# Adaptive-norm block with sparse attention, state-space mixer and gated feed-forward layer

A Trainium2 kernel in Tile, and a series of changes to it. Each change is traced through the code, then its result is given.

The kernel streams weight blocks through `wp`, splits each job's block into a high part `wh` and a low part `wl`, and multiplies them with `mm3` against activations that are split in the same way. A list of jobs drives everything: `run_jobs` processes the weight entries two jobs ahead, traces a job's matmuls, evacuates PSUM accumulators through the `deferred` queue, and advances generators that carry attention and the state-space scan in steps. `add_parts` starts the `w_s` products while the `ada1` modulation is still arriving, so the slices `h[:, k]` are written part by part between jobs. Pool tiles get their slots and semaphores from the framework, which orders accesses by the order in which the code traces them. The attention scratch in `flatpart` is cut by hand out of one tile, so there the order of tracing alone decides which value a read returns.

## The inputs

The reference program's inputs, by name, type and shape:

~~~text
x: float32 [1, 256, 2048]
c: float32 [1, 2048]
w_ada: float32 [1, 2048, 12288]
b_ada: float32 [1, 12288]
norm1_g: float32 [1, 2048]
w_in: float32 [1, 2048, 15248]
cq_norm_g: float32 [1, 512]
ckv_norm_g: float32 [1, 256]
kidx_norm_g: float32 [1, 64]
kidx_norm_b: float32 [1, 64]
w_uq: float32 [1, 512, 2048]
w_iq: float32 [1, 512, 1024]
w_uk: float32 [1, 256, 2048]
w_uv: float32 [1, 256, 2048]
rel_bias: float32 [32, 16]
conv_w: float32 [1, 4, 6144]
conv_b: float32 [1, 6144]
dt_bias: float32 [1, 64]
a_log: float32 [1, 64]
d_skip: float32 [1, 64]
ssm_norm_g: float32 [1, 4096]
w_proj_a: float32 [1, 2048, 2048]
w_proj_b: float32 [1, 4096, 2048]
w_out: float32 [1, 2048, 2048]
norm2_g: float32 [1, 2048]
w_gate: float32 [1, 2048, 5632]
w_up: float32 [1, 2048, 5632]
w_down: float32 [1, 5632, 2048]
final_g: float32 [2048]
~~~

## The kernel

This version passes the check below. Parts that the changes do not touch are left out, as marked.

~~~python
from collections import deque
from contextlib import ExitStack
import concourse.bass as bass
import concourse.tile as tile
from concourse import mybir
from concourse._compat import with_exitstack
from concourse.masks import make_identity
F32 = mybir.dt.float32
F32R = mybir.dt.float32r
AF = mybir.ActivationFunctionType
ALU = mybir.AluOpType
PSUM = bass.MemoryType.PSUM
DRAM = bass.MemoryType.DRAM
P = 128
NACC = 4
NSA = 6
LEAD = 5
PRIO = 400
PRIO2 = 400
RELU = 1
ORD = 1
AHEAD = 2
PAIRPS = 1
BG = (2, 6, 6, 24, 6)
ADAF = 10
DDP = 0
BGG = 1
EV0 = 1
EV1 = 0
SPOOL = 0
TILEW = True
PARTS = (2, 2, 4, 4, 4)
NS = 40
L = 256
D = 2048
KT = D // P
NH = 16
FF = 5632
FT = FF // P
EPS = 1e-6
NEG = -1e30
LOW = -2e38
GONE = -3e38
C_C, C_N1, C_BADA, C_CQ, C_CKV, C_CW, C_CB, C_SSM, C_N2, C_FIN = 0, 16, 32, 128, 132, 134, 326, 374, 406, 422
NCOLS = 438
@with_exitstack
# ... lines 47 to 68 left out
):
    nc = tc.nc
    act, dve, pool, pe = nc.scalar, nc.vector, nc.gpsimd, nc.tensor
    def open_pool(stack, name, bufs=1, space=None):
        kw = {} if space is None else {"space": space}
        if TILEW and name in ("pa1", "pa2", "pb1", "pb2", "pc", "pf"):
            kw["reuse_waits"] = "tile"
        return stack.enter_context(tc.tile_pool(name=name, bufs=bufs, **kw))
    cst = open_pool(ctx, "cst")
    wp = open_pool(ctx, "wp", 3)
    hp = open_pool(ctx, "hp")
    tmp = open_pool(ctx, "tmp", 2)
    psa = open_pool(ctx, "psa", NACC, PSUM)
    pss = open_pool(ctx, "pss", 8 - NACC, PSUM)
    dr = open_pool(ctx, "dr", 1, DRAM)
    bgp = open_pool(ctx, "bgp")
    stmx = ExitStack()
    mxp = open_pool(stmx, "mxp")
    def ps_side(name):
        return pss.tile([P, 512], F32, tag="ps", name=name)
# ... lines 89 to 94 left out
    def load_to(n):
        while state["loaded"] < min(n, len(entries)):
            e = state["loaded"]
            if e < LEAD:
                raw = part[:, 8 * e : 8 * e + 8].rearrange("p a b -> p (a b)")
            else:
                raw = wp.tile([P, 2048], F32, tag="raw", name=f"raw{e}")
            src = entries[e][0]
            nc.sync.dma_start(raw[:, : src.shape[1]], src)
            raws[e] = raw
            state["loaded"] += 1
    def process_to(n):
        while state["done"] <= n:
            e = state["done"]
            load_to(e + (8 if e < LEAD else 3))
            entries[e][1](raws.pop(e))
            state["done"] += 1
    def advance():
        for _ in range(len(gens)):
            g = gens.popleft()
            try:
                next(g)
                gens.append(g)
            except StopIteration:
                pass
        if serial:
            try:
                next(serial[0])
            except StopIteration:
                serial.popleft()
    def drain():
        while gens or serial:
            advance()
    class Job:
        def __init__(self, src, fn, pre=None, ticks=1, on_pool=False):
            self.on_pool = on_pool
            self.fn, self.pre, self.ticks = fn, pre, ticks
            self.entry = len(entries)
            entries.append((src, self.split))
        def split(self, raw):
            self.wh = wp.tile([P, 16, P], F32R, tag="wh", name=f"wh{self.entry}")
            self.wl = wp.tile([P, 16, P], F32R, tag="wl", name=f"wl{self.entry}")
            whf = self.wh.rearrange("p a b -> p (a b)")
            wlf = self.wl.rearrange("p a b -> p (a b)")
            act.activation(whf, raw, AF.Copy)
            eng = pool if self.on_pool else dve
            eng.tensor_tensor(wlf, raw, whf.bitcast(F32), op=ALU.subtract)
    jobs = []
    def flush():
        while deferred:
            deferred.popleft()[1]()
    def run_jobs():
        for i, job in enumerate(jobs):
            if ORD:
                flush()
            if ORD == 2:
                for _ in range(job.ticks):
                    advance()
            process_to(jobs[min(i + AHEAD, len(jobs) - 1)].entry)
            if job.pre:
                job.pre()
            state["job"] = i
            job.fn(job.wh, job.wl)
            while deferred and deferred[0][0] < i:
                deferred.popleft()[1]()
            if ORD < 2:
                for _ in range(job.ticks):
                    advance()
    def mm3(acc, wh, wl, rhs, first, last):
        pe.matmul(acc, wh, rhs, start=first, stop=last)
        pe.matmul(acc[:, :L], wl, rhs[:, :L], start=False, stop=last, skip_group_check=True)
    accs = {}
    def product_jobs(key, srcs, order, rhs, post, pre=None, ticks=1, pref=None):
        count, seen = {}, {}
        for m, _ in order:
            count[m] = count.get(m, 0) + 1
        def body(part):
            def fn(wh, wl):
                for t, (m, k) in enumerate(part):
                    n = seen.get(m, 0)
                    if n == 0:
                        if pref:
                            pref(m)
                        while deferred and len(deferred) + len(accs) >= NACC:
                            deferred.popleft()[1]()
                        accs[key, m] = psa.tile([P, 512], F32, tag="acc", name=f"acc_{key}_{m}")
                    acc = accs[key, m]
                    mm3(acc, wh[:, t], wl[:, t], rhs(k), n == 0, n == count[m] - 1)
                    seen[m] = n + 1
                    if n == count[m] - 1:
                        del accs[key, m]
                        deferred.append((state["job"], lambda m=m, acc=acc: post(m, acc)))
            return fn
        for g, src in enumerate(srcs):
            jobs.append(Job(src, body(order[16 * g : 16 * g + 16]), pre if g == 0 else None, ticks))
    def evac(acc, dst):
        lo = tmp.tile([P, L], F32, tag="ev", name="ev", bufs=3)
        act.activation(lo, acc[:, L:], AF.Copy)
        dve.tensor_tensor(dst, acc[:, :L], lo, op=ALU.add)
    def split_act(val, hl):
        act.activation(hl[:, :L], val, AF.Copy)
        dve.tensor_tensor(hl[:, L:], val, hl[:, :L].bitcast(F32), op=ALU.subtract)
    cc = cst.tile([P, NCOLS], F32, name="cc")
    nc.sync.dma_start(cc, cols)
    rw = mxp.tile([P, L], F32, name="rw")
    nc.sync.dma_start(rw, rows.partition_broadcast(P))
    dsk = mxp.tile([P, 32], F32, name="dsk")
# ... lines 202 to 204 left out
    ident = cst.tile([P, P], F32, name="ident")
    make_identity(nc, ident)
    ones = cst.tile([P, P], F32, name="ones")
    pool.memset(ones, 1.0)
    tri = mxp.tile([P, P], F32, name="tri")
    pool.affine_select(tri, ones, [[1, P]], ALU.is_ge, 0.0, base=0, channel_multiplier=-1)
    eps = cst.tile([P, 1], F32, name="eps")
    pool.memset(eps, EPS)
    cact = cst.tile([P, 16], F32, name="cact")
    a1 = cst.tile([P, 16], F32, name="a1")
    s1 = cst.tile([P, 16], F32, name="s1")
    mods = cst.tile([P, 4, 16], F32, name="mods")
    a2 = cst.tile([P, 16], F32, name="a2")
    dt = mxp.tile([P, 2, 64], F32, name="dt")
    acs = mxp.tile([P, 2, 64], F32, name="acs")
    dend = mxp.tile([P, 64], F32, name="dend")
    ctmp = cst.tile([P, 16], F32, name="ctmp")
# ... lines 222 to 225 left out
    d_z = dr.tile([32, P, L], F32, name="d_z")
    d_sa = dr.tile([16, P, L], F32, name="d_sa")
    d_x1 = dr.tile([16, P, L], F32, name="d_x1")
    d_sga = dr.tile([16, P, L], F32, name="d_sga")
    d_sgb = dr.tile([16, P, L], F32, name="d_sgb")
    d_acs = dr.tile([64, L], F32, name="d_acs")
    d_rb = dr.tile([16, 384], F32, name="d_rb")
    d_tz = dr.tile([16, P, 384], F32, name="d_tz")
    def inv_rms(dst, ps, n):
        act.activation(dst, ps, AF.Sqrt, bias=eps[: dst.shape[0]], scale=1.0 / n)
        dve.reciprocal(dst, dst)
    def rms_rows(sums, n, name):
        ps = ps_side(name)
        for c in range(2):
            for i, s in enumerate(sums):
                pe.matmul(
                    ps[:, c : c + 1], s[:, c * P : c * P + P], ones[:, 0:1], start=(i == 0), stop=(i == len(sums) - 1)
                )
        r = tmp.tile([P, 2], F32, tag="rcol", name="rcol")
        inv_rms(r, ps[:, 0:2], n)
        ps = ps_side(name + "b")
        for c in range(2):
            pe.matmul(
                ps[:, c * P : c * P + P], r[:, c : c + 1].to_broadcast([P, P]), ident, start=True, stop=True
            )
        return ps[:, :L]
    h = hp.tile([P, KT, 512], F32R, tag="h", name="h")
    A = {}
    sta, sts, st0 = ExitStack(), ExitStack(), ExitStack()
    pa = open_pool(sta, "pa")
    A["kv"] = pa.tile([P, 2, 512], F32R, name="kvs")
    A["cq"] = pa.tile([P, 4, 512], F32R, name="cqs")
    A["sc"] = pa.tile([P, 384], F32, name="sc")
    pS = open_pool(sts, "ps_part")
    part = pS.tile([P, NS, L], F32, name="part")
    p0 = open_pool(st0, "p0")
    xs0 = p0.tile([P, KT, L], F32, name="xs0")
    for q in range(4):
        nc.sync.dma_start(xs0[:, 4 * q : 4 * q + 4], x[4 * q : 4 * q + 4].rearrange("k p t -> p k t"))
    def norm1():
        r0 = p0.tile([P, L], F32, name="r0")
        ps = ps_side("n1")
        for k in range(KT):
            sq = p0.tile([P, L], F32, tag="sq", name="sq", bufs=2)
            act.activation(sq, xs0[:, k], AF.Square)
            pe.matmul(ps[:, :L], ones, sq, start=(k == 0), stop=(k == KT - 1))
        inv_rms(r0, ps[:, :L], D)
        return r0
    r0 = norm1()
    def ada1_entries(k0, n):
        w = 256 * n
        per = 2048 // w
        off = 16 * P * 256 * k0
        res = []
        def fn_for(a, b):
            def fn(raw):
                if a == 0:
                    state["acc"] = p0.tile([P, 256 * max(PARTS)], F32, tag="aacc", name=f"aacc{k0}", bufs=2)
                acc = state["acc"][:, :w]
                for k in range(a, b):
                    r = raw[:, w * (k - a) : w * (k - a) + w]
                    if k == 0:
                        dve.tensor_scalar(acc, r, cact[:, 0:1], None, op0=ALU.mult)
                    else:
                        dve.scalar_tensor_tensor(acc, r, cact[:, k : k + 1], acc, op0=ALU.mult, op1=ALU.add)
                if b == KT:
                    with tc.high_priority(PRIO):
                        finish(acc)
            return fn
        def finish(acc):
            for j, m in ((0, n),):
                ps = ps_side(f"ada{k0}_{j}")
                for b in range(j, j + m):
                    for i in range(2):
                        a = acc[:, (n * i + b) * P : (n * i + b + 1) * P]
                        c = i * n + b - j
                        pe.matmul(ps[:, c : c + 1], a, ones[:, 0:1], start=True, stop=True)
                o = k0 + j
                sl = slice(o, o + m)
                dve.tensor_tensor(s1[:, sl], ps[:, 0:m], cc[:, C_BADA + o : C_BADA + o + m], op=ALU.add)
                dve.tensor_tensor(
                    a1[:, sl], ps[:, n : n + m], cc[:, C_BADA + 16 + o : C_BADA + 16 + o + m], op=ALU.add
                )
                dve.scalar_tensor_tensor(
                    a1[:, sl], a1[:, sl], 1.0, cc[:, C_N1 + o : C_N1 + o + m], op0=ALU.add, op1=ALU.mult
                )
            for k in range(k0, k0 + n):
                val = p0.tile([P, L], F32, tag="hval", name="hval", bufs=4)
                dve.scalar_tensor_tensor(val, xs0[:, k], a1[:, k : k + 1], r0, op0=ALU.mult, op1=ALU.mult)
                act.activation(h[:, k, :L], val, AF.Identity, bias=s1[:, k : k + 1])
                dve.scalar_tensor_tensor(
                    h[:, k, L:], val, s1[:, k : k + 1], h[:, k, :L].bitcast(F32), op0=ALU.add, op1=ALU.subtract
                )
            if k0 + n == KT:
                st0.close()
                open_a1()
        for a in range(0, KT, per):
            b = min(a + per, KT)
            src = ada1[off + P * w * a : off + P * w * b].rearrange("(p f) -> p f", p=P)
            res.append((src, fn_for(a, b)))
        return res
    def ada2_entry(v, half, g):
        def fn(raw):
            if g == 0:
                state["acc2"] = bgp.tile([P, 1024], F32, tag="acc2", name=f"acc2_{v}_{half}")
            a = state["acc2"]
            for j in range(2):
                k = 2 * g + j
                r = raw[:, 1024 * j : 1024 * j + 1024]
                if k == 0:
                    dve.tensor_scalar(a, r, cact[:, 0:1], None, op0=ALU.mult)
                else:
                    dve.scalar_tensor_tensor(a, r, cact[:, k : k + 1], a, op0=ALU.mult, op1=ALU.add)
            if g == 7:
                ps = ps_side(f"ada2_{v}_{half}")
                for b in range(8):
                    pe.matmul(ps[:, b : b + 1], a[:, b * P : b * P + P], ones[:, 0:1], start=True, stop=True)
                o = C_BADA + 16 * (v + 2) + 8 * half
                s = slice(8 * half, 8 * half + 8)
                dve.tensor_tensor(mods[:, v, s], ps[:, 0:8], cc[:, o : o + 8], op=ALU.add)
                if v == 2:
                    o = C_N2 + 8 * half
                    dve.scalar_tensor_tensor(a2[:, s], mods[:, 2, s], 1.0, cc[:, o : o + 8], op0=ALU.add, op1=ALU.mult)
                if v in (0, 3):
                    dve.tensor_scalar(mods[:, v, s], mods[:, v, s], 0.5, None, op0=ALU.mult)
        entries.append((ada2[16 * v + 8 * half + g], fn))
    bg = deque()
    def add_bg(n=1):
        for _ in range(n):
            if bg:
                ada2_entry(*bg.popleft())
    hr = lambda k: h[:, k]
    def full(key, src, post, **kw):
        product_jobs(key, [src], [(0, k) for k in range(KT)], hr, lambda m, acc: post(acc), **kw)
    sta1, sta2 = ExitStack(), ExitStack()
    flatpart = part.rearrange("p a b -> p (a b)")
    slots = {"q": (0, 512), "k": (1024, 512), "v": (2048, 512), "t1": (3072, 512)}
    slots.update({"bm": (4096, 384), "lg": (5632, 384), "pT": (7168, 384)})
    turn = {}
    def att_tile(tag):
        a, n = slots[tag]
        i = turn[tag] = turn.get(tag, -1) + 1
        a += n * (i % (4 if n == 384 else 2))
        return flatpart[:, a : a + n]
    def open_a1():
        p1 = A["t"] = open_pool(sta1, "pa1", 2)
        A["qi"] = p1.tile([P, 8, L], F32, name="qi", bufs=1)
        A["kT"] = p1.tile([P, L], F32, name="kT", bufs=1)
        A["wi"] = p1.tile([P, 2, 16], F32, name="wi", bufs=1)
        A["kd"], A["wi0"], A["lat"] = part[:, 0], part[:, 1], part[:, 2:8]
    def open_a2():
        drain()
        sta1.close()
        A["t"] = open_pool(sta2, "pa2", 2)
        A["o"] = A["t"].tile([P, 16, 512], F32R, name="o", bufs=1)
    def bias_gen():
        pa = A["t"]
        oh = pa.tile([32, 384], F32, tag="oh", name="oh", bufs=1)
        rb = pa.tile([32, 16], F32, tag="rb", name="rb", bufs=1)
# ... lines 385 to 389 left out
        rs = pa.tile([16, 384], F32, tag="rs", name="rs", bufs=1)
# ... lines 391 to 395 left out
    def kd_gen():
# ... lines 397 to 401 left out
        tk = t.tile([P, 4, P], F32, tag="tk", name="tk", bufs=1)
# ... lines 403 to 405 left out
        st = t.tile([P, 2, 6], F32, tag="st", name="st", bufs=1)
        mv = t.tile([P, 2, 2], F32, tag="mv", name="mv", bufs=1)
# ... lines 408 to 413 left out
        v = t.tile([P, 2, 64], F32, tag="spv", name="spv", bufs=1)
        e = t.tile([P, 2, 64], F32, tag="spe", name="spe", bufs=1)
        u = t.tile([P, 2, 64], F32, tag="spu", name="spu", bufs=1)
        w = t.tile([P, 2, 64], F32, tag="spw", name="spw", bufs=1)
# ... lines 418 to 436 left out
        na = t.tile([P, 64], F32, tag="na", name="na", bufs=1)
        act.activation(na, rw[:, 192:256], AF.Exp)
        yield
        da = t.tile([P, 2, 64], F32, tag="da", name="da", bufs=1)
# ... lines 441 to 450 left out
        at = t.tile([64, L], F32, tag="at", name="at", bufs=1)
# ... lines 452 to 456 left out
    def norm_gen():
        t = A["t"]
        lat = A["lat"]
        sq = t.tile([P, 6, L], F32, tag="lsq", name="lsq", bufs=1)
# ... lines 461 to 467 left out
        rr = t.tile([P, 2, L], F32, tag="lrr", name="lrr", bufs=1)
# ... lines 469 to 471 left out
        ri = t.tile([P, 2, 1], F32, tag="ri", name="ri", bufs=1)
# ... lines 473 to 483 left out
        kn = t.tile([P, 2, P], F32, tag="kn", name="kn", bufs=1)
# ... lines 485 to 496 left out
    def index_gen():
        t = A["t"]
        sc, kT, wi = A["sc"], A["kT"], A["wi"]
        for hd in range(NH):
# ... lines 501 to 505 left out
            rl = t.tile([P, 384], F32, tag="rl", name="rl")
# ... lines 507 to 519 left out
        for r in range(8):
            for b, s in ((0, slice(0, 128)), (1, slice(128, 384))):
                m8 = t.tile([P, 8], F32, tag=f"m8{b}", name="m8")
# ... lines 523 to 529 left out
    def add_part(r, k0, n):
        def post(m, acc):
            lo = tmp.tile([P, L], F32, tag="ev", name="ev", bufs=3)
            act.activation(lo, acc[:, L:], AF.Copy)
            v = part[:, m]
            if r == 0 and EV0:
                act.activation(v, acc[:, :L], AF.Copy)
                pool.tensor_tensor(v, v, lo, op=ALU.add)
                return
            if r == 0:
                dve.tensor_tensor(v, acc[:, :L], lo, op=ALU.add)
                return
            pool.tensor_tensor(v, v, lo, op=ALU.add)
            if EV1 and m % EV1 == 0:
                hi = tmp.tile([P, L], F32, tag="ev", name="evh", bufs=3)
                act.activation(hi, acc[:, :L], AF.Copy)
                pool.tensor_tensor(v, v, hi, op=ALU.add)
            else:
                dve.tensor_tensor(v, acc[:, :L], v, op=ALU.add)
            if r < len(PARTS) - 1:
                return
            if m == 1:
                gens.append(bias_gen())
                gens.append(kd_gen())
            elif m == 7:
                gens.append(norm_gen())
            elif m >= 8:
                act.activation(v, v, AF.Tanh, scale=0.5)
                if m % 4 == 3:
                    d, i = (d_sga, m - 11) if m < 24 else (d_sgb, m - 27)
                    nc.sync.dma_start(d[i : i + 4].rearrange("m p t -> p m t"), part[:, m - 3 : m + 1])
        return [(m, k) for m in range(NS) for k in range(k0, k0 + n)], post
    def add_parts():
# ... lines 563 to 572 left out
        def body(tiles):
            def fn(wh, wl):
                for t, (r, m, k, post, n) in enumerate(tiles):
                    c = seen.get((r, m), 0)
                    if c == 0:
                        while deferred and len(deferred) + len(accs) >= NSA:
                            deferred.popleft()[1]()
                        i = state["sacc"] = state.get("sacc", -1) + 1
                        if i % NSA < NACC:
                            accs[r, m] = psa.tile([P, 512], F32, tag="acc", name=f"acc_s{r}_{m}")
                        else:
                            accs[r, m] = pss.tile([P, 512], F32, tag="ps", name=f"acc_s{r}_{m}")
                    acc = accs[r, m]
                    mm3(acc, wh[:, t], wl[:, t], h[:, k], c == 0, c == n - 1)
                    seen[r, m] = c + 1
                    if c == n - 1:
                        del accs[r, m]
                        deferred.append((state["job"], lambda m=m, acc=acc, post=post: post(m, acc)))
            return fn
        entries.extend(adas[0])
        for g in range(len(flat) // 16):
            jobs.append(Job(w_s[g], body(flat[16 * g : 16 * g + 16]), on_pool=SPOOL and g % SPOOL == SPOOL - 1))
            for r in range(len(PARTS) - 1):
                a = starts[r] // 16
                b = a + max(1, (starts[r + 1] - starts[r]) // 16 * ADAF // 10)
                if a <= g < b:
                    q = adas[r + 1]
                    entries.extend(q[len(q) * (g - a) // (b - a) : len(q) * (g - a + 1) // (b - a)])
    def add_iq():
        def post(m, acc):
            evac(acc, A["qi"][:, m])
        product_jobs(
            "iq", [w_iq[0], w_iq[1]], [(m, k) for m in range(8) for k in range(4)], lambda k: A["cq"][:, k], post
        )
    def add_z(j, ticks=1):
        def post(acc):
            z = tmp.tile([P, L], F32, tag="zv", name="zv")
            th = tmp.tile([P, L], F32, tag="zt", name="zt")
            evac(acc, z)
            act.activation(th, z, AF.Tanh, scale=0.5)
            dve.scalar_tensor_tensor(th, th, 1.0, z, op0=ALU.add, op1=ALU.mult)
            nc.sync.dma_start(d_z[j], th)
        full(f"z{j}", w_z[j], post, ticks=ticks)
    QS = 128.0 ** -0.5
    def head_gen(hd, q, k, v, t1):
        t = A["t"]
        o = A["o"][:, hd]
        i = hd % 2
        ps = ps_side(f"lg{hd}")
        pe.matmul(ps[:, 0:128], q[:, i, 0:128], k[:, i, 0:128], start=True, stop=True)
        pe.matmul(ps[:, 128:384], q[:, i, 128:256], k[:, i], start=True, stop=True)
        bm = att_tile("bm")
        sc = A["sc"]
        pool.tensor_tensor(bm[:, 0:128], t1[:, i, 128:256], sc[:, 0:128], op=ALU.add)
        pool.tensor_tensor(bm[:, 128:384], t1[:, i], sc[:, 128:384], op=ALU.add)
        yield
        lg = att_tile("lg")
        mx = t.tile([P, 4], F32, tag="mx", name="mx")
        for b, s in ((0, slice(0, 128)), (1, slice(128, 384))):
            dve.tensor_tensor_reduce(lg[:, s], ps[:, s], bm[:, s], 1.0, GONE, ALU.add, ALU.max, mx[:, b : b + 1])
        dve.tensor_scalar(mx[:, 0:2], mx[:, 0:2], -1.0, None, op0=ALU.mult)
        for b, s in ((0, slice(0, 128)), (1, slice(128, 384))):
            act.activation(lg[:, s], lg[:, s], AF.Exp, bias=mx[:, b : b + 1], accum_out=mx[:, 2 + b : 3 + b])
        yield
        dve.reciprocal(mx[:, 2:4], mx[:, 2:4])
        for b, s in ((0, slice(0, 128)), (1, slice(128, 384))):
            dve.tensor_scalar(lg[:, s], lg[:, s], mx[:, 2 + b : 3 + b], None, op0=ALU.mult)
        yield
        ps = ps_side(f"pT{hd}")
        for b in range(3):
            pe.transpose(ps[:, b * P : b * P + P], lg[:, b * P : b * P + P], ident)
        pT = att_tile("pT")
        act.activation(pT, ps[:, :384], AF.Copy)
        yield
        ps = ps_side(f"av{hd}")
        pe.matmul(ps[:, 0:128], v[:, 0, i * P : i * P + P], pT[:, 0:128], start=True, stop=True)
        pe.matmul(ps[:, 128:256], v[:, 0, i * P : i * P + P], pT[:, 128:256], start=True, stop=False)
        pe.matmul(ps[:, 128:256], v[:, 1, i * P : i * P + P], pT[:, 256:384], start=False, stop=True)
        yield
        split_act(ps[:, :L], o)
    def add_pair(j):
        def fn(wh, wl):
            flush()
            t = A["t"]
            kv, cq = A["kv"], A["cq"]
            q = att_tile("q").rearrange("p (a b) -> p a b", a=2)
            k = att_tile("k").rearrange("p (a b) -> p a b", a=2)
            v = att_tile("v").rearrange("p (a b) -> p a b", a=2)
            t1 = att_tile("t1").rearrange("p (a b) -> p a b", a=2)
            s = d_tz[2 * j : 2 * j + 2]
            nc.sync.dma_start(t1, bass.AP(s.tensor, s.offset + 127, [[383, P], [P * 384, 2], [1, L]]))
            for i in range(2):
                if i and PAIRPS:
                    acc = ps_side("acc_q")
                else:
                    acc = psa.tile([P, 512], F32, tag="acc", name="acc_q")
                for c in range(4):
                    mm3(acc, wh[:, 4 * i + c], wl[:, 4 * i + c], cq[:, c], c == 0, c == 3)
                lo = tmp.tile([P, L], F32, tag="ev", name="ev", bufs=3)
                act.activation(lo, acc[:, L:], AF.Copy, scale=QS)
                dve.scalar_tensor_tensor(q[:, i], acc[:, :L], QS, lo, op0=ALU.mult, op1=ALU.add)
            for i in range(2):
                if i and PAIRPS:
                    acc = ps_side("acc_k")
                else:
                    acc = psa.tile([P, 512], F32, tag="acc", name="acc_k")
                for c in range(2):
                    mm3(acc, wh[:, 8 + 2 * i + c], wl[:, 8 + 2 * i + c], kv[:, c], c == 0, c == 1)
                evac(acc, k[:, i])
            acc = psa.tile([P, 512], F32, tag="acc", name="acc_v")
            whv = wh.rearrange("p a b -> p (a b)")
            wlv = wl.rearrange("p a b -> p (a b)")
            for s in range(2):
                a = acc[:, s * L : s * L + L]
                for c in range(2):
                    vh = whv[:, 1536 + c * L : 1536 + c * L + L]
                    vl = wlv[:, 1536 + c * L : 1536 + c * L + L]
                    khi = kv[:, c, s * P : s * P + P]
                    klo = kv[:, c, L + s * P : L + s * P + P]
                    pe.matmul(a, khi, vh, start=(c == 0), stop=False)
                    pe.matmul(a, khi, vl, start=False, stop=False)
                    pe.matmul(a, klo, vh, start=False, stop=(c == 1))
            act.activation(v.rearrange("p a b -> p (a b)"), acc, AF.Copy)
            for i in range(2):
                gens.append(head_gen(2 * j + i, q, k, v, t1))
        jobs.append(Job(w_att[j], fn, ticks=2))
    def add_pa(m, pre=None):
        def post(_, acc):
            sa = tmp.tile([P, L], F32, tag="zt", name="sa")
            evac(acc, sa)
            dve.scalar_tensor_tensor(sa, A.pop(("sga", m)), 1.0, sa, op0=ALU.add, op1=ALU.mult)
            nc.sync.dma_start(d_sa[m], sa)
        def pref(_):
            sg = A["sga", m] = tmp.tile([P, L], F32, tag="zv", name="sgar")
            nc.sync.dma_start(sg, d_sga[m])
        product_jobs(f"pa{m}", [w_pa[m]], [(m, k) for k in range(KT)], lambda k: A["o"][:, k], post, pre=pre, pref=pref)
    stb = ExitStack()
    stb2 = ExitStack()
    B = {}
    def open_b():
        drain()
        flush()
        sta2.close()
# ... lines 716 to 718 left out
        B["pb"] = B["p"].tile([P, 16, L], F32, name="pbacc")
# ... lines 720 to 722 left out
        B["u"] = [t.tile([P, 3 + L], F32, name=f"u{i}") for i in range(2)]
        for u in B["u"]:
            pool.memset(u[:, 0:3], 0.0)
    def conv_post(g, i):
        j = 4 * g + i if i < 4 else (32 + g if i == 4 else 40 + g)
        def post(acc):
            t = B["t"]
            u = B["u"][i % 2]
            if i == 0:
                while len(serial) > 1:
                    advance()
                B["xc"] = t.tile([P, 4, L], F32, tag="xc", name="xc", bufs=2)
                B["bc"] = t.tile([P, 2, L], F32, tag="bc", name="bc", bufs=1)
                B["ar"] = t.tile([P, 8, L], F32, tag="ar", name="ar", bufs=1)
                nc.sync.dma_start(B["ar"], d_acs[8 * g : 8 * g + 8].partition_broadcast(P))
            evac(acc, u[:, 3:])
            c = t.tile([P, L], F32, tag="cv", name="cv", bufs=2)
            th = t.tile([P, L], F32, tag="ct", name="ct", bufs=1)
            w = lambda k: cc[:, C_CW + 48 * k + j : C_CW + 48 * k + j + 1]
            act.activation(c, u[:, 3:], AF.Identity, scale=w(3), bias=cc[:, C_CB + j : C_CB + j + 1])
            for k in range(3):
                dve.scalar_tensor_tensor(c, u[:, k : k + L], w(k), c, op0=ALU.mult, op1=ALU.add)
            act.activation(th, c, AF.Tanh)
            dst = B["xc"][:, i] if i < 4 else B["bc"][:, i - 4]
            dve.scalar_tensor_tensor(dst, th, 1.0, c, op0=ALU.add, op1=ALU.mult)
            if i == 5:
                serial.append(ssd_gen(g, B["xc"], B["bc"], B["ar"]))
        return post
    def ssd_gen(g, xc, bc, ar):
# ... lines 752 to 758 left out
        for c in range(2):
            s = slice(c * P, c * P + P)
            pe.matmul(pcb[:, s], bc[:, 0, s], bc[:, 1, s], start=True, stop=True)
        pe.transpose(pcb[:, 256:384], bc[:, 0, 0:P], ident)
        cbm = t.tile([P, 2, P], F32, tag="cbm", name="cbm", bufs=1)
        bt = t.tile([P, P], F32, tag="bt", name="bt", bufs=1)
        xd = t.tile([P, 2, 512], F32, tag="xd", name="xd", bufs=1)
        cd = t.tile([P, 8, P], F32, tag="cd", name="cd", bufs=1)
        act.activation(cd, ar[:, :, 128:256], AF.Exp)
        yield
        dd = ar
        for i in range(8):
            for c in range(2):
                a = acs[:, c, 8 * g + i : 8 * g + i + 1]
                s = dd[:, i, c * P : c * P + P]
                if RELU:
                    act.activation(s, s, AF.Relu, bias=a, scale=-1.0)
                    continue
                (pool if c and DDP else dve).tensor_scalar(s, s, a, a, op0=ALU.min, op1=ALU.subtract)
        ddf = dd.rearrange("p a b -> p (a b)")
        act.activation(ddf, ddf, AF.Exp, scale=-1.0 if RELU else 1.0)
        yield
        for c in range(2):
            dve.tensor_tensor(
# ... lines 783 to 787 left out
        dve.tensor_tensor(cbm, pcb[:, :L].rearrange("p (c t) -> p c t", c=2), tri[:, None, :].to_broadcast([P, 2, P]), op=ALU.mult)
        act.activation(bt, pcb[:, 256:384], AF.Copy)
        xe = t.tile([P, 512], F32, tag="xe", name="xe", bufs=1)
        pool.tensor_tensor(
            xe.rearrange("p (h q) -> p h q", h=8),
            xd[:, 0].rearrange("p (h q) -> p h q", h=8),
# ... lines 794 to 804 left out
        st = t.tile([P, 512], F32, tag="xe", name="sta", bufs=1)
        act.activation(st, pst, AF.Copy)
        yield
        sqa = t.tile([P, L], F32, tag="ysqa", name="ysqa", bufs=1)
        def load_z(j):
            z = t.tile([P, L], F32, tag="zr", name="zr", bufs=2)
            nc.sync.dma_start(z, d_z[4 * g + j])
            return z
        def finish(j, py, z):
            y = xc[:, j]
            dve.scalar_tensor_tensor(y, y, dsk[:, 4 * g + j : 4 * g + j + 1], py[:, :L], op0=ALU.mult, op1=ALU.add)
            pool.tensor_tensor(y, y, z, op=ALU.mult)
            sq = sqa if j == 0 else tmp.tile([P, L], F32, tag="zt", name="ysq")
            act.activation(sq, y, AF.Square, scale=0.5)
            if j:
                pool.tensor_tensor(sqa, sqa, sq, op=ALU.add)
# ... lines 821 to 840 left out
        y = B["y"][g] = B["p"].tile([P, 4, 512], F32R, tag="y", name="y", bufs=4)
# ... lines 842 to 850 left out
    ssm_half = mxp.tile([P, 32], F32, name="ssm_half")
    dve.tensor_scalar(ssm_half, cc[:, C_SSM : C_SSM + 32], 0.5, None, op0=ALU.mult)
    def add_conv(g, i, pre=None):
        full(f"cv{g}_{i}", w_ssm[6 * g + i], conv_post(g, i), pre=pre, ticks=3 if g < 3 else 2)
    def add_pb(q, mp, pre=None, ticks=1):
        def post(m, acc):
            lo = tmp.tile([P, L], F32, tag="ev", name="ev", bufs=3)
            act.activation(lo, acc[:, L:], AF.Copy)
            pb = B["pb"][:, m]
            if q == 0:
                dve.tensor_tensor(pb, acc[:, :L], lo, op=ALU.add)
                return
            pool.tensor_tensor(pb, pb, lo, op=ALU.add)
            dve.tensor_tensor(pb, acc[:, :L], pb, op=ALU.add)
            if q == 3:
                merge(m, pb)
        def rhs(k):
            g = 2 * q + k // 4
            while g not in B["done"]:
                advance()
            return B["y"][g][:, k % 4]
# ... lines 872 to 874 left out
    def open_c():
        drain()
        stb2.close()
        Cc["p"] = open_pool(stb, "pc")
        Cc["mg"] = Cc["p"].tile([P, 16, 512], F32R, name="mg")
        Cc["sgb"] = {}
    def merge_load(m):
        sg = tmp.tile([P, L], F32, tag="zv", name="sgr")
        sa = tmp.tile([P, L], F32, tag="zt", name="sar")
        nc.sync.dma_start(sg, d_sgb[m])
        nc.sync.dma_start(sa, d_sa[m])
        Cc["ld", m] = sg, sa
    def merge(m, pb):
        sg, sa = Cc.pop(("ld", m))
        dve.scalar_tensor_tensor(pb, sg, 1.0, pb, op0=ALU.add, op1=ALU.mult)
        pool.tensor_tensor(pb, pb, sa, op=ALU.add)
        split_act(pb, Cc["mg"][:, m])
        Cc["done"] = m
    def sum_squares(pool_, val, first, last, key):
        if first:
            act.activation(ctmp[:, 0:1], eps, AF.Sqrt)
        sq = tmp.tile([P, L], F32, tag="zv", name="sqs")
        act.activation(sq, val, AF.Square)
        if last:
            key["last"] = sq
        elif first:
            key["acc"] = pool_.tile([P, L], F32, tag="ssq", name="ssq") if pool_ else key["x2"][:, 16]
            pool.tensor_copy(key["acc"], sq)
        else:
            pool.tensor_tensor(key["acc"], key["acc"], sq, op=ALU.add)
    def add_out(m):
        def rhs(k):
            if k > Cc["done"]:
                flush()
            return Cc["mg"][:, k]
        def pref(_):
            if m == 0:
                Cc["x1"] = B["pb"]
            nc.sync.dma_start(Cc["x1"][:, m], x[m])
        def post(_, acc):
            x1 = Cc["x1"][:, m]
            dve.scalar_tensor_tensor(x1, acc[:, L:], mods[:, 0, m : m + 1], x1, op0=ALU.mult, op1=ALU.add)
            dve.scalar_tensor_tensor(x1, acc[:, :L], mods[:, 0, m : m + 1], x1, op0=ALU.mult, op1=ALU.add)
            nc.sync.dma_start(d_x1[m], x1)
            sum_squares(Cc["p"], x1, m == 0, m == 15, Cc)
        product_jobs(f"out{m}", [w_out[m]], [(m, k) for k in range(KT)], rhs, post, pref=pref)
    Fd = {}
    stf = ExitStack()
    def norm2():
        with tc.high_priority(PRIO2):
            flush()
            drain()
            r = rms_rows([Cc["acc"], Cc["last"]], D, "n2")
            norm2_rest(r)
    def norm2_rest(r):
        h2 = Fd["h2"] = hp.tile([P, KT, 512], F32R, tag="h", name="h2")
        for k in range(KT):
            val = Cc["x1"][:, k]
            dve.scalar_tensor_tensor(val, val, a2[:, k : k + 1], r, op0=ALU.mult, op1=ALU.mult)
            act.activation(h2[:, k, :L], val, AF.Identity, bias=mods[:, 1, k : k + 1])
            dve.scalar_tensor_tensor(
                h2[:, k, L:], val, mods[:, 1, k : k + 1], h2[:, k, :L].bitcast(F32), op0=ALU.add, op1=ALU.subtract
            )
        stb.close()
        stmx.close()
        Fd["p"] = open_pool(stf, "pf")
        Fd["act"] = Fd["p"].tile([P, FT, 512], F32R, name="ffact")
    NK = 3
    def gu_post(m, acc):
        i = m // 2
        if m % 2 == 0:
            Fd["g"] = tmp.tile([P, L], F32, tag="zv", name="gv")
# ... lines 947 to 949 left out
        u = tmp.tile([P, L], F32, tag="zt", name="uv")
        th = tmp.tile([P, L], F32, tag="ev", name="th", bufs=3)
# ... lines 952 to 956 left out
    def add_gu_first():
        order = [(m, k) for k in range(KT) for m in range(2 * NK)]
        def body(tiles):
            def fn(wh, wl):
                for t, (m, k) in enumerate(tiles):
                    if k == 0:
                        kw = dict(tag="acc") if m < NACC else dict(tag="ps")
                        accs["g", m] = (psa if m < NACC else pss).tile([P, 512], F32, name=f"acc_g{m}", **kw)
                    mm3(accs["g", m], wh[:, t], wl[:, t], Fd["h2"][:, k], k == 0, k == KT - 1)
                    if k == KT - 1:
                        acc = accs.pop(("g", m))
                        deferred.append((state["job"], lambda m=m, acc=acc: gu_post(m, acc)))
            return fn
        for g in range(2 * NK):
            jobs.append(Job(w_gu[g], body(order[16 * g : 16 * g + 16]), norm2 if g == 0 else None))
    def add_gu(i):
        product_jobs(
            f"gu{i}", [w_gu[2 * i], w_gu[2 * i + 1]], [(2 * i + m, k) for m in range(2) for k in range(KT)],
            lambda k: Fd["h2"][:, k], gu_post,
        )
    def add_down():
        def pref(m):
            if m == 0:
                Fd["x2"] = hp.tile([P, 32, L], F32, tag="h", name="x2")
            nc.sync.dma_start(Fd["x2"][:, m], d_x1[m])
        def post(m, acc):
            x2 = Fd["x2"][:, m]
            dve.scalar_tensor_tensor(x2, acc[:, L:], mods[:, 3, m : m + 1], x2, op0=ALU.mult, op1=ALU.add)
            dve.scalar_tensor_tensor(x2, acc[:, :L], mods[:, 3, m : m + 1], x2, op0=ALU.mult, op1=ALU.add)
            sum_squares(None, x2, m == 0, m == 15, Fd)
            act.activation(x2, x2, AF.Copy, scale=cc[:, C_FIN + m : C_FIN + m + 1])
        product_jobs(
            "dn", [w_dn[g] for g in range(44)], [(m, k) for m in range(16) for k in range(FT)],
            lambda k: Fd["act"][:, k], post, pref=pref,
        )
    bg_last = deque((3, half, g) for half in range(2) for g in range(8))
    bg.extend((v, half, g) for v in (0, 2, 1) for half in range(2) for g in range(8))
    zs = iter(range(32))
    add_parts()
    add_iq()
    class Spread:
        def __init__(self, jobs_, n):
            self.jobs, self.n, self.i = jobs_, n, 0
        def __call__(self):
            a, b = self.n * self.i // self.jobs, self.n * (self.i + 1) // self.jobs
            add_bg(b - a)
            self.i += 1
    sp = Spread(8, BG[0])
    for i in range(8):
        add_z(next(zs))
        sp()
    first_pair = len(jobs)
    sp = Spread(20, BG[1])
    for j in range(8):
        add_pair(j)
        sp()
        add_z(next(zs), ticks=2)
        sp()
    for _ in range(4):
        add_z(next(zs))
        sp()
    sp = Spread(16, BG[2])
    for m in range(16):
        add_pa(m, pre=drain if m == 0 else None)
        sp()
    pbs = iter([(q, mp) for q in range(4) for mp in range(8)])
    nz = 20
    sp = Spread(48, BG[3])
    for g in range(8):
        for i in range(6):
            add_conv(g, i, pre=open_b if g == 0 and i == 0 else None)
            sp()
            if i % 2:
# ... lines 1030 to 1051 left out
    add_down()
    def hook(job, fn):
        old = job.pre
        def pre():
            if old:
                old()
            fn()
        job.pre = pre
    hook(jobs[NS], lambda: (flush(), drain()))
    hook(jobs[NS + 2], lambda: (flush(), gens.append(index_gen())))
    hook(jobs[first_pair], open_a2)
    run_jobs()
    flush()
    drain()
    rp = rms_rows([Fd["acc"], Fd["last"]], D, "nf")
    r = Fd["x2"][:, 17]
    act.activation(r, rp, AF.Copy)
    for i, (a, b) in enumerate(((0, 1), (1, 4), (4, 7), (11, 16), (7, 10), (10, 11))):
        eng = pool if a == 11 else dve
        v = Fd["x2"][:, a:b]
        eng.tensor_tensor(v, v, r[:, None, :].to_broadcast([P, b - a, L]), op=ALU.mult)
        (nc.scalar if i % 2 else nc.sync).dma_start(out[a:b].rearrange("m p t -> p m t"), v)
# ... lines 1074 to 1079 left out
    def tiles(w):
        k, m = w.shape
        return w.reshape(k // P, P, m // P, P).transpose(2, 1, 0, 3).reshape(m // P, P, -1)
# ... lines 1083 to 1150 left out
_INS = [
# ... lines 1152 to 1154 left out
def kernel(**inputs):
# ... lines 1156 to 1161 left out
    for name in _INS:
        a = packed[name]
        arrays[f"in_{name}_dram"] = a
        args.append(nc.dram_tensor(f"in_{name}_dram", a.shape, mybir.dt.from_np(a.dtype), kind="ExternalInput").ap())
    args.append(nc.dram_tensor("out_0_dram", (16, P, L), F32, kind="ExternalOutput").ap())
# ... lines 1167 to 1172 left out
~~~

## The check

Each version is built for the chip and then run in the instruction-level simulator with its race detector on. The run must end, and the outputs must be finite and agree with the reference within bounds. A version can fail by a data race (a PSUM bank conflict among them), a semaphore race, a deadlock, NaN or inf, wrong values, a read of memory that it has not written, or a refusal by the build. The simulator fills memory that was never written with NaN and refuses most reads of bytes that still belong to an earlier tile. Tile gives a tile its slot at its first write; tiles of one tag take their slots in the order in which the code first writes them, while other ready work may be reordered; a deadlock over slots is found when the kernel is built.

## Change 1, to the kernel above

~~~diff
--- before.py
+++ after.py
@@ -594,7 +594,7 @@
             jobs.append(Job(w_s[g], body(flat[16 * g : 16 * g + 16]), on_pool=SPOOL and g % SPOOL == SPOOL - 1))
             for r in range(len(PARTS) - 1):
                 a = starts[r] // 16
-                b = a + max(1, (starts[r + 1] - starts[r]) // 16 * ADAF // 10)
+                b = a + ADAF
                 if a <= g < b:
                     q = adas[r + 1]
                     entries.extend(q[len(q) * (g - a) // (b - a) : len(q) * (g - a + 1) // (b - a)])
~~~

The change makes the window of `w_s` jobs over which each later part's `ada1` entries are queued a fixed `ADAF` jobs, in place of a length derived from `starts`. Two things are to be checked: whether `state["acc"]` still names a part's own accumulator at each of that part's entries, and whether `finish` writes every slice `h[:, k]` before the first `mm3` that reads it.

A part of n slices has 40·n tiles, so `PARTS = (2, 2, 4, 4, 4)` starts the parts at jobs 0, 5, 10, 20 and 30. With `b = a + ADAF`, part 1's four entries land behind jobs 2, 4, 7 and 9. Part 2's window is jobs 5 to 14, and its first entry lands behind job 6. There `if a == 0:` rebinds `state["acc"]`, so part 1's last two entries accumulate into part 2's tile. That fault would show only as wrong values in the finished output.

Job 5 opens part 1, and its first tile reads `h[:, 2]`. Before `job.fn`, `process_to` reaches job 7's own entry, so it covers only what was queued behind jobs 0 to 6: two of part 1's four entries. `finish` runs in the fourth, in job 8's turn. Part 0's `finish` has written `h[:, 0]` and `h[:, 1]`, but nothing has written `h[:, 2]`. No earlier write exists to order `mm3(acc, wh[:, t], wl[:, t], h[:, k], c == 0, c == n - 1)` behind, so the tensor engine reads never-written bytes of `h`, which ends the run before any output is compared.

Verdict: it reads memory that it has not written, or goes out of bounds.

Result: the version read memory that it had not written, or went out of bounds.

~~~text
RuntimeError: Attempt to read data for sbuf tensor h_120 (id: 22) accessed memory that's uninitialized
~~~

## Change 2, to the kernel above

~~~diff
--- before.py
+++ after.py
@@ -289,28 +289,20 @@
                     else:
                         dve.scalar_tensor_tensor(acc, r, cact[:, k : k + 1], acc, op0=ALU.mult, op1=ALU.add)
                 if b == KT:
-                    with tc.high_priority(PRIO):
-                        finish(acc)
+                    finish(acc)
             return fn
         def finish(acc):
-            for j, m in ((0, n),):
-                ps = ps_side(f"ada{k0}_{j}")
-                for b in range(j, j + m):
-                    for i in range(2):
-                        a = acc[:, (n * i + b) * P : (n * i + b + 1) * P]
-                        c = i * n + b - j
-                        pe.matmul(ps[:, c : c + 1], a, ones[:, 0:1], start=True, stop=True)
-                o = k0 + j
-                sl = slice(o, o + m)
-                dve.tensor_tensor(s1[:, sl], ps[:, 0:m], cc[:, C_BADA + o : C_BADA + o + m], op=ALU.add)
-                dve.tensor_tensor(
-                    a1[:, sl], ps[:, n : n + m], cc[:, C_BADA + 16 + o : C_BADA + 16 + o + m], op=ALU.add
-                )
-                dve.scalar_tensor_tensor(
-                    a1[:, sl], a1[:, sl], 1.0, cc[:, C_N1 + o : C_N1 + o + m], op0=ALU.add, op1=ALU.mult
-                )
+            ps = ps_side(f"ada{k0}")
+            for b in range(2 * n):
+                pe.matmul(ps[:, b : b + 1], acc[:, b * P : b * P + P], ones[:, 0:1], start=True, stop=True)
+            sl = slice(k0, k0 + n)
+            dve.tensor_tensor(s1[:, sl], ps[:, 0:n], cc[:, C_BADA + k0 : C_BADA + k0 + n], op=ALU.add)
+            dve.tensor_tensor(a1[:, sl], ps[:, n : 2 * n], cc[:, C_BADA + 16 + k0 : C_BADA + 16 + k0 + n], op=ALU.add)
+            dve.scalar_tensor_tensor(
+                a1[:, sl], a1[:, sl], 1.0, cc[:, C_N1 + k0 : C_N1 + k0 + n], op0=ALU.add, op1=ALU.mult
+            )
             for k in range(k0, k0 + n):
-                val = p0.tile([P, L], F32, tag="hval", name="hval", bufs=4)
+                val = p0.tile([P, L], F32, tag="hval", name="hval", bufs=2)
                 dve.scalar_tensor_tensor(val, xs0[:, k], a1[:, k : k + 1], r0, op0=ALU.mult, op1=ALU.mult)
                 act.activation(h[:, k, :L], val, AF.Identity, bias=s1[:, k : k + 1])
                 dve.scalar_tensor_tensor(
~~~

The change runs `finish` at ordinary priority, folds its loops into one pass over `2 * n` columns, and gives the `hval` tag two buffers in place of four. Two things are to be checked: whether each column of `ps` receives the `acc` block that `s1` and `a1` expect, and whether two `hval` slots let every `val` be read before its slot is rewritten, without a deadlock.

Matmul `b` of the new loop writes column `b` of `ps` from block `b` of `acc`, for `b` from 0 to 2n − 1. The replaced loop paired block `n * i + b` with column `i * n + b`, the same numbers. `s1` takes columns 0 to n − 1 and `a1` columns n to 2n − 1, at most eight columns in one bank. Each matmul starts and stops its own column. The Trainium skill's page "PSUM — Partial Sum Buffer" states that a starting matmul clears bits over the bank and not data, so finished columns survive.

Each `val` is written by `dve`, read by `act` into `h[:, k, :L]` and read by `dve` into `h[:, k, L:]`. With two slots, the third `val` of a part waits for both readers of the first. Those readers stand earlier in the code and need nothing from the third, so no circle closes. For `ps`, `flush()` runs before `process_to`, and 16 tiles per job divide evenly by n, so no accumulator is left open. Dropping the priority changes scheduling only; the tracked dependencies on `h` remain.

Verdict: it passes the check.

Result: the version passed the check.

## Change 3, on top of change 2

~~~diff
--- before.py
+++ after.py
@@ -15,21 +15,18 @@
 NACC = 4
 NSA = 6
 LEAD = 5
-PRIO = 400
-PRIO2 = 400
-RELU = 1
 ORD = 1
 AHEAD = 2
 PAIRPS = 1
 BG = (2, 6, 6, 24, 6)
-ADAF = 10
+ADAF = 8
 DDP = 0
 BGG = 1
 EV0 = 1
 EV1 = 0
 SPOOL = 0
 TILEW = True
-PARTS = (2, 2, 4, 4, 4)
+PARTS = (4, 4, 4, 4)
 NS = 40
 L = 256
 D = 2048
@@ -263,13 +260,14 @@
     for q in range(4):
         nc.sync.dma_start(xs0[:, 4 * q : 4 * q + 4], x[4 * q : 4 * q + 4].rearrange("k p t -> p k t"))
     def norm1():
+        sqa = p0.tile([P, L], F32, name="sqa")
         r0 = p0.tile([P, L], F32, name="r0")
-        ps = ps_side("n1")
         for k in range(KT):
-            sq = p0.tile([P, L], F32, tag="sq", name="sq", bufs=2)
+            sq = p0.tile([P, L], F32, tag="sq", name="sq", bufs=2) if k else sqa
             act.activation(sq, xs0[:, k], AF.Square)
-            pe.matmul(ps[:, :L], ones, sq, start=(k == 0), stop=(k == KT - 1))
-        inv_rms(r0, ps[:, :L], D)
+            if k:
+                pool.tensor_tensor(sqa, sqa, sq, op=ALU.add)
+        act.activation(r0, rms_rows([sqa], D, "n1"), AF.Copy)
         return r0
     r0 = norm1()
     def ada1_entries(k0, n):
@@ -586,7 +584,7 @@
             jobs.append(Job(w_s[g], body(flat[16 * g : 16 * g + 16]), on_pool=SPOOL and g % SPOOL == SPOOL - 1))
             for r in range(len(PARTS) - 1):
                 a = starts[r] // 16
-                b = a + max(1, (starts[r + 1] - starts[r]) // 16 * ADAF // 10)
+                b = a + ADAF
                 if a <= g < b:
                     q = adas[r + 1]
                     entries.extend(q[len(q) * (g - a) // (b - a) : len(q) * (g - a + 1) // (b - a)])
@@ -763,12 +761,9 @@
             for c in range(2):
                 a = acs[:, c, 8 * g + i : 8 * g + i + 1]
                 s = dd[:, i, c * P : c * P + P]
-                if RELU:
-                    act.activation(s, s, AF.Relu, bias=a, scale=-1.0)
-                    continue
                 (pool if c and DDP else dve).tensor_scalar(s, s, a, a, op0=ALU.min, op1=ALU.subtract)
         ddf = dd.rearrange("p a b -> p (a b)")
-        act.activation(ddf, ddf, AF.Exp, scale=-1.0 if RELU else 1.0)
+        act.activation(ddf, ddf, AF.Exp)
         yield
         for c in range(2):
             dve.tensor_tensor(
@@ -883,8 +878,6 @@
         split_act(pb, Cc["mg"][:, m])
         Cc["done"] = m
     def sum_squares(pool_, val, first, last, key):
-        if first:
-            act.activation(ctmp[:, 0:1], eps, AF.Sqrt)
         sq = tmp.tile([P, L], F32, tag="zv", name="sqs")
         act.activation(sq, val, AF.Square)
         if last:
@@ -905,7 +898,9 @@
             nc.sync.dma_start(Cc["x1"][:, m], x[m])
         def post(_, acc):
             x1 = Cc["x1"][:, m]
-            dve.scalar_tensor_tensor(x1, acc[:, L:], mods[:, 0, m : m + 1], x1, op0=ALU.mult, op1=ALU.add)
+            lo = tmp.tile([P, L], F32, tag="ev", name="ev", bufs=3)
+            act.activation(lo, acc[:, L:], AF.Copy, scale=mods[:, 0, m : m + 1])
+            pool.tensor_tensor(x1, x1, lo, op=ALU.add)
             dve.scalar_tensor_tensor(x1, acc[:, :L], mods[:, 0, m : m + 1], x1, op0=ALU.mult, op1=ALU.add)
             nc.sync.dma_start(d_x1[m], x1)
             sum_squares(Cc["p"], x1, m == 0, m == 15, Cc)
@@ -913,12 +908,9 @@
     Fd = {}
     stf = ExitStack()
     def norm2():
-        with tc.high_priority(PRIO2):
-            flush()
-            drain()
-            r = rms_rows([Cc["acc"], Cc["last"]], D, "n2")
-            norm2_rest(r)
-    def norm2_rest(r):
+        flush()
+        drain()
+        r = rms_rows([Cc["acc"], Cc["last"]], D, "n2")
         h2 = Fd["h2"] = hp.tile([P, KT, 512], F32R, tag="h", name="h2")
         for k in range(KT):
             val = Cc["x1"][:, k]
@@ -1058,7 +1050,7 @@
     rp = rms_rows([Fd["acc"], Fd["last"]], D, "nf")
     r = Fd["x2"][:, 17]
     act.activation(r, rp, AF.Copy)
-    for i, (a, b) in enumerate(((0, 1), (1, 4), (4, 7), (11, 16), (7, 10), (10, 11))):
+    for i, (a, b) in enumerate(((0, 3), (3, 6), (11, 16), (6, 9), (9, 11))):
         eng = pool if a == 11 else dve
         v = Fd["x2"][:, a:b]
         eng.tensor_tensor(v, v, r[:, None, :].to_broadcast([P, b - a, L]), op=ALU.mult)
~~~

The change sets four equal `PARTS` with a fixed `ADAF` window, sums `norm1` on `pool`, computes `dd` with min and subtract, drops the raised priorities, and reworks the `x1` update and output slices. Two things are to be checked: whether each part's `h` slices are written before its `w_s` jobs read them, and whether `ddf` after `AF.Exp` holds the same decay as before.

Four parts of 160 tiles start at jobs 0, 10, 20 and 30. Each part has eight `ada1` entries, because `w` is 1024 and `per` is 2. Windows of eight jobs from 0, 10 and 20 put one entry behind each job, the last behind jobs 7, 17 and 27. `process_to` looks two jobs ahead, so `finish` is traced in the turns of jobs 6, 16 and 26, before the first readers, jobs 10, 20 and 30. The windows do not overlap, so `state["acc"]` stays with one part.

The new `dd` is min(s, a) − a, which is min(s − a, 0). The old form was max(a − s, 0) with its sign turned inside `AF.Exp`, which is the same exponent, so `ddf` holds the same decay.

In `norm1`, `pool` sums the sixteen squares in SBUF, then `rms_rows` contracts the partitions and spreads the result to every row. For `x1`, `act` scales the low half out of PSUM, `pool` adds `lo`, and `dve` adds the high half. The five output slices cover 0 to 15 once.

Verdict: it passes the check.

Result: the version passed the check.

## Change 4, on top of change 3

~~~diff
--- before.py
+++ after.py
@@ -350,12 +350,12 @@
     sta1, sta2 = ExitStack(), ExitStack()
     flatpart = part.rearrange("p a b -> p (a b)")
     slots = {"q": (0, 512), "k": (1024, 512), "v": (2048, 512), "t1": (3072, 512)}
-    slots.update({"bm": (4096, 384), "lg": (5632, 384), "pT": (7168, 384)})
+    slots.update({"bm": (4096, 384), "lg": (5248, 384), "pT": (6400, 384)})
     turn = {}
     def att_tile(tag):
         a, n = slots[tag]
         i = turn[tag] = turn.get(tag, -1) + 1
-        a += n * (i % (4 if n == 384 else 2))
+        a += n * (i % (3 if n == 384 else 2))
         return flatpart[:, a : a + n]
     def open_a1():
         p1 = A["t"] = open_pool(sta1, "pa1", 2)
@@ -965,7 +965,9 @@
             nc.sync.dma_start(Fd["x2"][:, m], d_x1[m])
         def post(m, acc):
             x2 = Fd["x2"][:, m]
-            dve.scalar_tensor_tensor(x2, acc[:, L:], mods[:, 3, m : m + 1], x2, op0=ALU.mult, op1=ALU.add)
+            lo = tmp.tile([P, L], F32, tag="ev", name="ev", bufs=3)
+            act.activation(lo, acc[:, L:], AF.Copy, scale=mods[:, 3, m : m + 1])
+            pool.tensor_tensor(x2, x2, lo, op=ALU.add)
             dve.scalar_tensor_tensor(x2, acc[:, :L], mods[:, 3, m : m + 1], x2, op0=ALU.mult, op1=ALU.add)
             sum_squares(None, x2, m == 0, m == 15, Fd)
             act.activation(x2, x2, AF.Copy, scale=cc[:, C_FIN + m : C_FIN + m + 1])
~~~

The change packs the `bm`, `lg` and `pT` regions of `flatpart` with three turns each in place of four, and splits the low-half update of `x2` between `act` and `pool`. Two things are to be checked: whether every `att_tile` region is read for the last time before its turn comes round again, and whether `x2` receives both halves of `acc`, scaled by `mods`, before `sum_squares`.

`att_tile` returns slices of the one tile `part`, so code order decides which value a read returns. `bm` now spans columns 4096 to 5247, `lg` 5248 to 6399 and `pT` 6400 to 7551, all behind `t1`, which ends at 4095. A pair takes two turns of each tag, so a slice comes round no earlier than the next pair. `ticks=2` on the pair job and on its `add_z` give four advances per pair. Counted from a head's start, `bm` is written at advance 1 and read at 2, `lg` is written at 2 and last read by `pe.transpose` at 4, and `pT` is written at 4 and read at 5. The next pair writes these tags at 5, 6 and 8, after each last read.

For `x2`, `act` scales `acc[:, L:]` by `mods` into `lo`, `pool` adds `lo`, and `dve` adds the scaled `acc[:, :L]`. `pool` touches SBUF only. Each step reads what the one before wrote, and the `AF.Square` in `sum_squares` reads `x2` after them, with both halves present.

Verdict: it passes the check.

Result: the version passed the check.

## Change 5, on top of change 3

~~~diff
--- before.py
+++ after.py
@@ -12,13 +12,10 @@
 PSUM = bass.MemoryType.PSUM
 DRAM = bass.MemoryType.DRAM
 P = 128
-NACC = 4
+NACC = 3
 NSA = 6
 LEAD = 5
-ORD = 1
-AHEAD = 2
-PAIRPS = 1
-BG = (2, 6, 6, 24, 6)
+BG = (3, 8, 6, 20, 6)
 ADAF = 8
 DDP = 0
 BGG = 1
@@ -76,7 +73,7 @@
     hp = open_pool(ctx, "hp")
     tmp = open_pool(ctx, "tmp", 2)
     psa = open_pool(ctx, "psa", NACC, PSUM)
-    pss = open_pool(ctx, "pss", 8 - NACC, PSUM)
+    pss = open_pool(ctx, "pss", 5, PSUM)
     dr = open_pool(ctx, "dr", 1, DRAM)
     bgp = open_pool(ctx, "bgp")
     stmx = ExitStack()
@@ -142,21 +139,15 @@
             deferred.popleft()[1]()
     def run_jobs():
         for i, job in enumerate(jobs):
-            if ORD:
-                flush()
-            if ORD == 2:
-                for _ in range(job.ticks):
-                    advance()
-            process_to(jobs[min(i + AHEAD, len(jobs) - 1)].entry)
+            process_to(jobs[min(i + 2, len(jobs) - 1)].entry)
             if job.pre:
                 job.pre()
             state["job"] = i
             job.fn(job.wh, job.wl)
             while deferred and deferred[0][0] < i:
                 deferred.popleft()[1]()
-            if ORD < 2:
-                for _ in range(job.ticks):
-                    advance()
+            for _ in range(job.ticks):
+                advance()
     def mm3(acc, wh, wl, rhs, first, last):
         pe.matmul(acc, wh, rhs, start=first, stop=last)
         pe.matmul(acc[:, :L], wl, rhs[:, :L], start=False, stop=last, skip_group_check=True)
@@ -350,12 +341,12 @@
     sta1, sta2 = ExitStack(), ExitStack()
     flatpart = part.rearrange("p a b -> p (a b)")
     slots = {"q": (0, 512), "k": (1024, 512), "v": (2048, 512), "t1": (3072, 512)}
-    slots.update({"bm": (4096, 384), "lg": (5632, 384), "pT": (7168, 384)})
+    slots.update({"bm": (4096, 384), "lg": (5248, 384), "pT": (6400, 384)})
     turn = {}
     def att_tile(tag):
         a, n = slots[tag]
         i = turn[tag] = turn.get(tag, -1) + 1
-        a += n * (i % (4 if n == 384 else 2))
+        a += n * (i % (3 if n == 384 else 2))
         return flatpart[:, a : a + n]
     def open_a1():
         p1 = A["t"] = open_pool(sta1, "pa1", 2)
@@ -594,7 +585,7 @@
         product_jobs(
             "iq", [w_iq[0], w_iq[1]], [(m, k) for m in range(8) for k in range(4)], lambda k: A["cq"][:, k], post
         )
-    def add_z(j, ticks=1):
+    def add_z(j):
         def post(acc):
             z = tmp.tile([P, L], F32, tag="zv", name="zv")
             th = tmp.tile([P, L], F32, tag="zt", name="zt")
@@ -602,7 +593,7 @@
             act.activation(th, z, AF.Tanh, scale=0.5)
             dve.scalar_tensor_tensor(th, th, 1.0, z, op0=ALU.add, op1=ALU.mult)
             nc.sync.dma_start(d_z[j], th)
-        full(f"z{j}", w_z[j], post, ticks=ticks)
+        full(f"z{j}", w_z[j], post)
     QS = 128.0 ** -0.5
     def head_gen(hd, q, k, v, t1):
         t = A["t"]
@@ -652,20 +643,14 @@
             s = d_tz[2 * j : 2 * j + 2]
             nc.sync.dma_start(t1, bass.AP(s.tensor, s.offset + 127, [[383, P], [P * 384, 2], [1, L]]))
             for i in range(2):
-                if i and PAIRPS:
-                    acc = ps_side("acc_q")
-                else:
-                    acc = psa.tile([P, 512], F32, tag="acc", name="acc_q")
+                acc = psa.tile([P, 512], F32, tag="acc", name="acc_q")
                 for c in range(4):
                     mm3(acc, wh[:, 4 * i + c], wl[:, 4 * i + c], cq[:, c], c == 0, c == 3)
                 lo = tmp.tile([P, L], F32, tag="ev", name="ev", bufs=3)
                 act.activation(lo, acc[:, L:], AF.Copy, scale=QS)
                 dve.scalar_tensor_tensor(q[:, i], acc[:, :L], QS, lo, op0=ALU.mult, op1=ALU.add)
             for i in range(2):
-                if i and PAIRPS:
-                    acc = ps_side("acc_k")
-                else:
-                    acc = psa.tile([P, 512], F32, tag="acc", name="acc_k")
+                acc = psa.tile([P, 512], F32, tag="acc", name="acc_k")
                 for c in range(2):
                     mm3(acc, wh[:, 8 + 2 * i + c], wl[:, 8 + 2 * i + c], kv[:, c], c == 0, c == 1)
                 evac(acc, k[:, i])
@@ -685,7 +670,7 @@
             act.activation(v.rearrange("p a b -> p (a b)"), acc, AF.Copy)
             for i in range(2):
                 gens.append(head_gen(2 * j + i, q, k, v, t1))
-        jobs.append(Job(w_att[j], fn, ticks=2))
+        jobs.append(Job(w_att[j], fn))
     def add_pa(m, pre=None):
         def post(_, acc):
             sa = tmp.tile([P, L], F32, tag="zt", name="sa")
@@ -965,7 +950,9 @@
             nc.sync.dma_start(Fd["x2"][:, m], d_x1[m])
         def post(m, acc):
             x2 = Fd["x2"][:, m]
-            dve.scalar_tensor_tensor(x2, acc[:, L:], mods[:, 3, m : m + 1], x2, op0=ALU.mult, op1=ALU.add)
+            lo = tmp.tile([P, L], F32, tag="ev", name="ev", bufs=3)
+            act.activation(lo, acc[:, L:], AF.Copy, scale=mods[:, 3, m : m + 1])
+            pool.tensor_tensor(x2, x2, lo, op=ALU.add)
             dve.scalar_tensor_tensor(x2, acc[:, :L], mods[:, 3, m : m + 1], x2, op0=ALU.mult, op1=ALU.add)
             sum_squares(None, x2, m == 0, m == 15, Fd)
             act.activation(x2, x2, AF.Copy, scale=cc[:, C_FIN + m : C_FIN + m + 1])
@@ -994,7 +981,7 @@
     for j in range(8):
         add_pair(j)
         sp()
-        add_z(next(zs), ticks=2)
+        add_z(next(zs))
         sp()
     for _ in range(4):
         add_z(next(zs))
~~~

The change sets `NACC` to 3, drops the flush before each job, halves the ticks around attention pairs, gives `bm`, `lg` and `pT` three turns, and splits the `x2` update. Two things are to be checked: whether each `psa` accumulator is evacuated before its slot is needed again, and whether `head_gen` reads `v` before a later `add_pair` writes the same region of `flatpart`.

`add_pair` calls `flush()`, then takes five `psa` tiles, each copied out in the code before the next is taken. In `product_jobs`, `while deferred and len(deferred) + len(accs) >= NACC` evacuates before a fourth is taken. In the `w_s` jobs, six accumulators split three and three between `psa` and `pss`. Three slots suffice.

`v` has two turns, so pair j + 2 takes pair j's region. All regions lie in the single tile `part`, so a read returns whatever the code wrote there last. `head_gen` reads `v` in its fifth step, after four `yield` lines. `Job(w_att[j], fn)` and `add_z(next(zs))` now bring one `advance()` each. Pair j's heads take steps 1 and 2 in their own pair's jobs, and steps 3 and 4 in pair j + 1's. Then pair j + 2's `fn` runs `act.activation(v.rearrange("p a b -> p (a b)"), acc, AF.Copy)`, and only the `advance()` after it takes step 5. For j = 0 to 5, twelve of sixteen heads weight another pair's values, so `A["o"]` and the output are wrong, with every access initialised and ordered.

Verdict: it gives wrong values.

Result: the version gave wrong values.

~~~text
output 0 (1, 256, 2048): relative error 9.850e-01 (under 2e-2 is asked for); farthest at (0, 23, 1455): 3.1823861598968506 for -5.541941165924072
~~~

## Change 6, on top of change 3

~~~diff
--- before.py
+++ after.py
@@ -26,7 +26,7 @@
 EV1 = 0
 SPOOL = 0
 TILEW = True
-PARTS = (4, 4, 4, 4)
+PARTS = (2, 2, 4, 4, 4)
 NS = 40
 L = 256
 D = 2048
@@ -260,14 +260,13 @@
     for q in range(4):
         nc.sync.dma_start(xs0[:, 4 * q : 4 * q + 4], x[4 * q : 4 * q + 4].rearrange("k p t -> p k t"))
     def norm1():
-        sqa = p0.tile([P, L], F32, name="sqa")
         r0 = p0.tile([P, L], F32, name="r0")
+        ps = ps_side("n1")
         for k in range(KT):
-            sq = p0.tile([P, L], F32, tag="sq", name="sq", bufs=2) if k else sqa
+            sq = p0.tile([P, L], F32, tag="sq", name="sq", bufs=2)
             act.activation(sq, xs0[:, k], AF.Square)
-            if k:
-                pool.tensor_tensor(sqa, sqa, sq, op=ALU.add)
-        act.activation(r0, rms_rows([sqa], D, "n1"), AF.Copy)
+            pe.matmul(ps[:, :L], ones, sq, start=(k == 0), stop=(k == KT - 1))
+        inv_rms(r0, ps[:, :L], D)
         return r0
     r0 = norm1()
     def ada1_entries(k0, n):
@@ -965,7 +964,9 @@
             nc.sync.dma_start(Fd["x2"][:, m], d_x1[m])
         def post(m, acc):
             x2 = Fd["x2"][:, m]
-            dve.scalar_tensor_tensor(x2, acc[:, L:], mods[:, 3, m : m + 1], x2, op0=ALU.mult, op1=ALU.add)
+            lo = tmp.tile([P, L], F32, tag="ev", name="ev", bufs=3)
+            act.activation(lo, acc[:, L:], AF.Copy, scale=mods[:, 3, m : m + 1])
+            pool.tensor_tensor(x2, x2, lo, op=ALU.add)
             dve.scalar_tensor_tensor(x2, acc[:, :L], mods[:, 3, m : m + 1], x2, op0=ALU.mult, op1=ALU.add)
             sum_squares(None, x2, m == 0, m == 15, Fd)
             act.activation(x2, x2, AF.Copy, scale=cc[:, C_FIN + m : C_FIN + m + 1])
~~~

The change sets `PARTS` to five groups while keeping the fixed `ADAF` window, accumulates the `norm1` squares by matmul, and splits the low-half update of `x2` between `act` and `pool`. Two things are to be checked: whether each `h[:, k]` is written by `finish` before a `w_s` job reads it, and whether `state["acc"]` belongs to one part from its first `ada1` entry to its last.

`PARTS = (2, 2, 4, 4, 4)` gives parts of 80, 80, 160, 160 and 160 tiles, which start at jobs 0, 5, 10, 20 and 30. With `b = a + ADAF` and `ADAF = 8`, part 1's four entries spread over jobs 0 to 7 and land behind jobs 1, 3, 5 and 7. Job 5 is part 1's first and reads `h[:, 2]`. Its `process_to` stops at job 7's own entry, so three of the four entries have run. `finish` sits in the fourth, which job 6's turn processes. Part 0 wrote only `h[:, 0]` and `h[:, 1]`, so the `mm3` of job 5 reads bytes of `h` that nothing has written.

Part 2's window is jobs 5 to 12, one entry per job. Its first entry follows part 1's third behind job 5 and rebinds `state["acc"]`. Part 1's fourth entry, behind job 7, therefore accumulates into part 2's tile, and its `finish` sums the wrong columns. This second fault would give wrong values, but the unwritten read in job 5 stops the run before values are compared.

Verdict: it reads memory that it has not written, or goes out of bounds.

Result: the version read memory that it had not written, or went out of bounds.

~~~text
RuntimeError: Attempt to read data for sbuf tensor h_120 (id: 22) accessed memory that's uninitialized
~~~
